# A change to a kernel

A Trainium2 kernel in raw Bass. Each change is traced through the code before it is run; then its result is given, and at the end why.

## The inputs

From the reference program:

~~~python
D_MODEL = 1024
BATCH = 1
SEQ = 256
DEPTH = 1
CHUNK = 64
Q_BLOCK = 2 * CHUNK
HEAD_DIM = 64
CONV_CH = 256
CONV_W = 3
SB_HEADS = 6
FOX_HEADS = 6
SB_DIM = SB_HEADS * HEAD_DIM
FOX_DIM = FOX_HEADS * HEAD_DIM
D_MIX = CONV_CH + SB_DIM + FOX_DIM
D_IN = 3 * CONV_CH + 3 * SB_DIM + 3 * FOX_DIM + FOX_HEADS
N_MOD = 6
N_EXPERTS = 32
TOP_K = 4
D_EXPERT = D_MODEL
SWIGLU_ALPHA = 1.702
SWIGLU_LIMIT = 7.0
EPS = 1e-6
DEPTH_2 = 2
CTX_LEN = 256
GRID_W = 64
NA_HEADS = 6
NA_WIN_ROWS = 8
NA_WIN_COLS = 16
GLA_HEADS = 4
GLA_DK = 32
GLA_DV = 64
GLA_RANK = 16
GLA_GATE_NORM = 16.0
GLA_CHUNK = 64
GQA_Q_HEADS = 6
GQA_KV_HEADS = 2
GQA_REP = GQA_Q_HEADS // GQA_KV_HEADS
Q_BLOCK_2 = 128
ROPE_THETA = 10000.0
ROPE_AXIS_PAIRS = HEAD_DIM // 4
FFN_HIDDEN = ((8 * D_MODEL + 3 * 256 - 1) // (3 * 256)) * 256
NA_W = NA_HEADS * HEAD_DIM
GLA_KW = GLA_HEADS * GLA_DK
GLA_VW = GLA_HEADS * GLA_DV
GQA_QW = GQA_Q_HEADS * HEAD_DIM
GQA_KVW = GQA_KV_HEADS * HEAD_DIM
LN_EPS = 1e-5
def setup_inputs(seed=0):
    out = dict(first_inputs(seed))
    for name, value in second_inputs(seed + 1).items():
        if name != "x":
            out[name + "_2"] = value
    return out
def setup_inputs(seed=0):
    import zlib
    import numpy as np
    out = dict(_drawn_inputs(seed))
    spreads = {}
    factors = {'sb_q_g': 5.863,
     'sb_k_g': 6.691,
     'fox_q_g': 6.221,
     'fox_k_g': 4.97,
     'router_b': 3.468,
     'b_mlp1': 8.0,
     'b_mlp2': 8.0,
     'ctx_2': 4.228,
     'b_ada_2': 5.556,
     'na_rpb_2': 64.0,
     'gla_wa2_2': 6.472,
     'gla_ba_2': 45.082,
     'gla_norm_w_2': 8.0,
     'gqa_qnorm_w_2': 8.0,
     'gqa_knorm_w_2': 8.0}
    for name, (base, spread) in spreads.items():
        noise = np.random.default_rng([zlib.crc32(name.encode()), seed]).standard_normal(out[name].shape)
        drawn = base * np.exp(spread * noise) if base else spread * noise
        out[name] = jnp.asarray(drawn.astype(out[name].dtype))
    for name, factor in factors.items():
        out[name] = (out[name] * factor).astype(out[name].dtype)
    return out
~~~

## The kernel

This version passes the check below. Parts that the changes do not touch are left out, as marked.

~~~python
from contextlib import ExitStack, contextmanager
import numpy as np
import concourse.bass as bass
from concourse import mybir
F32 = mybir.dt.float32
F32R = mybir.dt.float32r
U32 = mybir.dt.uint32
I32 = mybir.dt.int32
ALU = mybir.AluOpType
ACT = mybir.ActivationFunctionType
AX_X = mybir.AxisListType.X
P = 128
D = 1024
KC = D // P
S = 256
HD = 64
HEADS = 6
CONV = 256
EXPERTS = 32
# ... lines 20 to 22 left out
LAYERS = 2
GH, GDK, GDV = 4, 32, 64
# ... lines 25 to 30 stand in the diff
EPS_RMS = 1e-6
EPS_LN = 1e-5
ALPHA = (2.0 * LAYERS) ** 0.25
# ... lines 34 to 39 stand in the diff
CW = 256
MODS = 6 * D // CW
# ... lines 42 to 48 left out
def shape_tables():
    i = np.arange(P)
    f = np.float32
    t = {
# ... lines 53 to 55 left out
        "ones": np.ones((P, 256), f),
        "fold": (i[:, None] % 32 == np.arange(2)[None, :]).astype(f),
        "halves": (i[:, None] // 64 == i[None, :] // 64).astype(f),
# ... lines 59 to 68 stand in the diff
    strict = i[None, :] < i[:, None]
    t["causal"] = np.concatenate([z, np.where(causal, 0, NEG)], 1).astype(f)
    t["strictneg"] = np.concatenate([z, np.where(strict, 0, NEG)], 1).astype(f)
# ... lines 72 to 95 left out
    return np.concatenate(list(t.values()), axis=1)
def pack(parts):
    at, where = 0, {}
# ... lines 99 to 101 left out
    return np.ascontiguousarray(np.concatenate(list(parts.values()), axis=1)), where
# ... lines 103 to 142 left out
        self.sem, self.base, self.count = sem, 0, 0
    def one(self):
        self.count += 1
        return 1
    def at(self, n):
        return self.base + n
class Builder:
    def __init__(self, nc, dram, where):
        self.nc, self.dram, self.where = nc, dram, where
        self.ctx = ExitStack()
        self.counters = []
        self.names = {}
    def sb(self, name, shape, dt=F32, ctx=None):
        self.names[name] = self.names.get(name, 0) + 1
        if self.names[name] > 1:
            name += f"_{self.names[name]}"
        return (ctx or self.ctx).enter_context(self.nc.sbuf_tensor(name, shape, dt))
    def counter(self, name):
        s = Counter(self.ctx.enter_context(self.nc.semaphore(name)))
        self.counters.append(s)
        return s
# ... lines 164 to 170 left out
        at, n = self.where[name]
        return self.vecs[:, at:at + n]
    def tab(self, name):
        at, n = self.twhere[name]
        return self.tables[:, at:at + n]
    def allocate(self):
        nc = self.nc
        self.bank = [self.ctx.enter_context(nc.psum_tensor(f"bank{i}", [P, 512], F32)) for i in range(8)]
        self.ring = self.sb("ring", [P, SLOTS, KC, CW])
        self.landed = [self.ctx.enter_context(nc.semaphore(f"landed{i}")) for i in range(SLOTS)]
# ... lines 181 to 188 left out
        self.pe_ready = self.counter("pe_ready")
        self.dve_ready = self.counter("dve_ready")
# ... lines 191 to 236 left out
        self.n_moe = len(plan)
# ... lines 238 to 257 left out
        self.free_at = []
# ... lines 259 to 261 left out
    def refill(self, sp, chunks):
        end = min(self.next_issue + chunks, self.issue_end)
        for n in range(self.next_issue, end):
            if n >= SLOTS:
                counter, value = self.free_at[n - SLOTS]
# ... lines 267 to 270 left out
    def plan_use(self, groups, whole=()):
        v, split, first = self.sums_ready.count, self.lo_ready.count, self.next_use
# ... lines 273 to 282 left out
    def plan_side(self, sides, bias, nv):
# ... lines 284 to 286 left out
        first = self.next_use
# ... lines 288 to 291 left out
        return dict(first=first, x0=x0, chunks=x1 - x0, bias=bias, nv=nv)
# ... lines 293 to 306 left out
    def side_step(self, pe, side, step):
        x, quarter = step // 4, step % 4
        nv, n = side["nv"], side["first"] + x
        w, landed = self.slot(n)
# ... lines 311 to 321 left out
        pe.wait_ge(self.rows_taken.sem, self.rows_taken.at(side["chunks"]))
        self.side_turn(side, side["chunks"] - 1).then_inc(self.rows_turned.sem, self.rows_turned.one())
# ... lines 324 to 334 left out
    def slot(self, n):
# ... lines 336 to 339 left out
    def split_high(self, act, bufs, first, x):
        depth = bufs[0].shape[1]
        kn, width = self.shape[first + x]
        src, landed = self.slot(first + x)
# ... lines 344 to 348 left out
    def split_low(self, dve, bufs, first, x, nth):
        depth = bufs[0].shape[1]
        kn, width = self.shape[first + x]
        src, _ = self.slot(first + x)
# ... lines 353 to 363 left out
            def _(sp):
                self.load(sp, self.vecs[:, :], self.dram["vecs"])
                self.load(sp, self.tables[:, :], self.dram["tables"])
                self.load(sp, self.res[:, :, 0:S], self.dram["x"])
                self.load(sp, self.res[:, :, S:2 * S], self.dram["ctx"])
                self.refill(sp, SLOTS)
                sp.wait_ge(self.loaded, self.n_loaded)
    def modulation(self, bias, chunks):
        nc = self.nc
        nv, c, pair = 1, self.cond[:, :, 0:1], self.cond_pair[:, :, 0:2]
        src, src_pair = (self.vec(x).rearrange("p (k v) -> p k v", k=KC) for x in ("c", "cc"))
        out = self.bank[7][:, 0:48 * nv].rearrange("p (i v) -> p i v", v=nv)
        n = self.plan_use([1] * chunks, whole=range(chunks))
        with ExitStack() as ctx, self.stage() as block:
            line = self.sb("mod_line", [P, chunks * CW], ctx=ctx)
            @block.gpsimd
            def _(pool):
                nc.gpsimd.memset(self.cond[:, :, :], 0.0).then_inc(self.pool_ready.sem, self.pool_ready.one())
                nc.gpsimd.memset(self.cond_pair[:, :, :], 0.0).then_inc(self.pool_ready.sem, self.pool_ready.one())
            @block.scalar
            def _(act):
                act.wait_ge(self.pool_ready.sem, self.pool_ready.at(2))
                nc.scalar.activation(c, src, ACT.Sigmoid).then_inc(self.act_ready.sem, self.act_ready.one())
                nc.scalar.activation(pair, src_pair, ACT.Sigmoid).then_inc(self.act_ready.sem, self.act_ready.one())
                for i in range(chunks):
                    act.wait_ge(self.sums_ready.sem, self.sums_ready.at(i + 1))
                    nc.scalar.copy(line[:, i * CW:(i + 1) * CW], self.bank[i % 4][:, 0:CW])\
                        .then_inc(self.sums_taken.sem, self.sums_taken.one())
            @block.vector
            def _(dve):
                dve.wait_ge(self.act_ready.sem, self.act_ready.at(1))
                nc.vector.tensor_tensor(c, c, src, ALU.mult).then_inc(self.dve_ready.sem, self.dve_ready.one())
                dve.wait_ge(self.act_ready.sem, self.act_ready.at(2))
                nc.vector.tensor_tensor(pair, pair, src_pair, ALU.mult)
                dve.wait_ge(self.pe_ready.sem, self.pe_ready.at(1))
# ... lines 399 to 402 left out
            def _(pe):
                pe.wait_ge(self.dve_ready.sem, self.dve_ready.at(1))
                for i in range(chunks + 1):
                    if i < chunks:
                        w, landed = self.slot(n + i)
                        pe.wait_ge(self.landed[(n + i) % SLOTS], landed)
# ... lines 409 to 416 left out
                mm.then_inc(self.pe_ready.sem, self.pe_ready.one())
# ... lines 418 to 428 stand in the diff
                    nc.vector.tensor_tensor(self.h[:, k, S:2 * S], self.res[:, k, 0:S],
# ... lines 430 to 434 left out
                dve.wait_ge(self.pe_ready.sem, self.pe_ready.at(1))
# ... lines 436 to 443 left out
            def _(pe):
                for k in range(KC):
                    pe.wait_ge(self.dve_ready.sem, self.dve_ready.at(k + 1))
                    mm = nc.tensor.matmul(total, self.tab("ones")[:, 0:P], self.h[:, k, S:2 * S],
                                          start=(k == 0), stop=(k == KC - 1))
                mm.then_inc(self.pe_ready.sem, self.pe_ready.one())
# ... lines 450 to 472 left out
    def project(self, layout, width, tok, feat):
        nc = self.nc
        tokens = lambda part: part[3] if len(part) > 3 else width
        tiles = lambda part: tokens(part) // P if part[1] == "tok" else 1
        chunks = len(layout)
# ... lines 478 to 489 left out
        with ExitStack() as ctx, self.stage() as block:
# ... lines 491 to 493 left out
            def _(pe):
                at = -1
                for g, (i, (c0, c1), kind, place, t, n_tok) in enumerate(groups()):
                    if i != at:
# ... lines 498 to 501 left out
                        else:
                            w, landed = self.slot(n + i)
# ... lines 504 to 540 left out
            def _(dve):
                for i in nth:
                    self.split_low(dve, bufs, n, i, nth[i])
                    if i == 0:
                        self.input_low(dve, x, width)
            @block.sync
            def _(sp):
                self.refill(sp, chunks)
# ... lines 549 to 558 left out
                        mm = nc.tensor.transpose(self.bank[g % 8][0:rows, P * b:P * b + P], src, self.tab("ident"))
                    mm.then_inc(self.pe_ready.sem, self.pe_ready.one())
            @block.scalar
            def _(act):
                for g in range(0, len(jobs), 2):
                    sources, rows, dst = jobs[g]
                    act.wait_ge(self.pe_ready.sem, self.pe_ready.at(g + 1))
                    nc.scalar.copy(dst, self.bank[g % 8][0:rows, 0:P * len(sources)])\
                        .then_inc(self.act_ready.sem, self.act_ready.one())
            @block.vector
            def _(dve):
                for g in range(1, len(jobs), 2):
                    sources, rows, dst = jobs[g]
                    dve.wait_ge(self.pe_ready.sem, self.pe_ready.at(g + 1))
                    nc.vector.tensor_copy(dst, self.bank[g % 8][0:rows, 0:P * len(sources)])\
                        .then_inc(self.dve_ready.sem, self.dve_ready.one())
    def attention(self, units, name, side=None):
        nc = self.nc
        count = len(units)
        ident = self.tab("ident")
# ... lines 579 to 626 left out
                def _(sp):
                    self.refill(sp, side["chunks"])
# ... lines 629 to 731 left out
            def _(act):
                for i in range(4):
                    self.split_high(act, bufs, n, i)
                    if i == 0:
                        self.input_high(act, x, width)
# ... lines 737 to 755 left out
            def _(sp):
                self.refill(sp, 4)
    def first_block(self):
# ... lines 759 to 761 left out
        with ExitStack() as ctx:
# ... lines 763 to 791 left out
            self.transposes([([ytok[:, t, P * (2 * i + c):P * (2 * i + c) + P] for c in range(2) for t in range(2)], P,
# ... lines 793 to 799 stand in the diff
        sq = self.sb("b1_sq", [P, 768], ctx=ctx)
# ... lines 801 to 804 left out
        side = self.plan_side(SIDES1["conv"], "b_ada", 1)
# ... lines 806 to 809 left out
        with self.stage() as block:
            @block.gpsimd
            def _(pool):
# ... lines 813 to 829 left out
                pool.wait_ge(self.pe_ready.sem, self.pe_ready.at(1))
# ... lines 831 to 834 left out
            def _(sp):
                self.refill(sp, side["chunks"])
# ... lines 837 to 925 left out
    def group_norm(self):
        nc = self.nc
        with ExitStack() as ctx, self.stage() as block:
# ... lines 929 to 947 left out
            def _(pe):
                for c in range(4):
                    pe.wait_ge(self.dve_ready.sem, self.dve_ready.at(c + 1))
                    nc.tensor.matmul(self.bank[c][:, :], self.tab("halves"),
                                                       sq[:, 2 * c:2 * c + 2, :], start=True, stop=True)\
                                                           .then_inc(self.pe_ready.sem, self.pe_ready.one())
# ... lines 954 to 962 left out
    def experts(self):
        with ExitStack() as ctx:
# ... lines 965 to 967 left out
            self.item_place = self.sb("moe_item_place", [P, 2, ITEMW], ctx=ctx)
            self.item_gate = self.sb("moe_item_gate", [P, 2, ITEMW], ctx=ctx)
            self.item_row = self.sb("moe_item_row", [P, ITEMW], ctx=ctx)
# ... lines 971 to 979 stand in the diff
        top = self.sb("rt_top", [P, 2, 8], ctx=ctx)
# ... lines 981 to 986 left out
        chosen = self.sb("rt_chosen", [P, 2, EXPERTS], ctx=ctx)
        chosen_t = self.sb("rt_chosen_t", [EXPERTS, S], ctx=ctx)
        place_t = self.sb("rt_place_t", [EXPERTS, S], ctx=ctx)
# ... lines 990 to 995 stand in the diff
        raw = self.bank[0][:, 0:2 * EXPERTS].rearrange("p (t e) -> p t e", e=EXPERTS)
# ... lines 997 to 1002 stand in the diff
        items = self.tab("iota")[0:EXPERTS, :]
        upto, ones = self.tab("upto"), self.tab("ones")
        pieces = [(t, half) for t in range(2) for half in range(2)]
        side = self.plan_side((0, FRONT2), "b_ada0", 2)
        with self.stage() as block:
            @block.sync
# ... lines 1009 to 1014 stand in the diff
                for t in range(2):
# ... lines 1016 to 1018 left out
                mm.then_inc(self.pe_ready.sem, self.pe_ready.one())
# ... lines 1020 to 1029 left out
                    mm = nc.tensor.transpose(self.bank[1][0:EXPERTS, P * t:P * t + P], comb[:, t, :], self.tab("ident"))
                mm.then_inc(self.pe_ready.sem, self.pe_ready.one())
                pe.wait_ge(self.dve_ready.sem, self.dve_ready.at(3))
                nc.tensor.matmul(among[:, 0:P], chosen[:, 0, :], upto, start=True, stop=True)
# ... lines 1034 to 1047 stand in the diff
                    nc.tensor.matmul(tables[:, 0, t, 0:ITEMW], ones[0:EXPERTS, 0:P], less[:, :], start=False, stop=True)
                    nc.tensor.matmul(tables[:, 1, t, 0:ITEMW], comb_t[:, c], owns[:, :], start=True, stop=True)
                nc.tensor.matmul(ids, self.tab("line")[0:EXPERTS, :], owns[:, :], start=True, stop=True)
                nc.tensor.matmul(used, ones[0:EXPERTS, 0:1], owns[:, :], start=True, stop=True)
                nc.tensor.matmul(first_rows, self.tab("line4")[0:EXPERTS, :], owns[:, :], start=True, stop=True)\
                    .then_inc(self.pe_ready.sem, self.pe_ready.one())
# ... lines 1054 to 1057 left out
            def _(dve):
# ... lines 1059 to 1061 left out
                dve.wait_ge(self.pe_ready.sem, self.pe_ready.at(1))
# ... lines 1063 to 1095 left out
                dve.wait_ge(self.pe_ready.sem, self.pe_ready.at(2))
                nc.vector.tensor_scalar(chosen_t[:, :], self.bank[1][0:EXPERTS, 0:S], 0.0, None, ALU.is_gt)\
# ... lines 1098 to 1125 stand in the diff
                nc.vector.reduce_sum(pairs[:, :], used.rearrange("p (i two) -> p two i", two=2)[:, 0, :], AX_X)\
                    .then_inc(step.sem, step.one())
# ... lines 1128 to 1144 left out
    def mixture(self, comb_t, b2, ctx):
# ... lines 1146 to 1155 stand in the diff
        y = self.sb("moe_y", [PAIR, D], ctx=ctx)
        back = self.sb("moe_back", [PAIR, S], ctx=ctx)
        sel = self.sb("moe_sel", [P, 2, PAIR], ctx=ctx)
# ... lines 1159 to 1165 stand in the diff
        halves_done = self.counter("moe_halves_done")
# ... lines 1167 to 1173 stand in the diff
            @block.tensor
            def _(pe):
# ... lines 1176 to 1183 left out
                def free(i, at):
                    pe.wait_ge(turned_taken.sem, i * products + (4 + at))
                def turn_hidden(i, q, half):
                    pe.wait_ge(hidden.sem, i * 4 + (q + 1))
                    for j in range(2):
# ... lines 1189 to 1195 stand in the diff
                            pe.wait_ge(landed[j % slots], i * 32 + 16 * (j // slots + 1))
# ... lines 1197 to 1212 stand in the diff
                                         skip_group_check=True)
                for d in range(KC):
                    mm = nc.tensor.matmul(acc(d), b2[:, P * d:P * d + P], comb_t[:, :], start=(d % 2 == 0), stop=False,
                                          skip_group_check=True)
                    if d < slots // 2:
                        mm.then_inc(halves_done.sem, 1)
                pe.wait_ge(sel_ready.sem, 1)
                for g in range(4):
# ... lines 1221 to 1235 stand in the diff
                    for g in range(4):
# ... lines 1237 to 1239 left out
                    for t in range(2):
                        mm = nc.tensor.transpose(misc(1)[:, P * t:P * t + P], gated[:, t, :], ident)
# ... lines 1242 to 1253 stand in the diff
                def take(dst, half):
# ... lines 1255 to 1262 left out
                with act.Fori(0, n) as i:
                    sigmoid(i, 0)
                    for q in range(3):
                        sigmoid(i, q + 1)
                        act.wait_ge(turned.sem, i * products + (4 + q + 1))
                        take(hid[:, 2 * q:2 * q + 2, :], q % 2)
                    for g in range(4):
                        act.wait_ge(turned.sem, i * products + (4 + 3 + g + 1))
                        take(x[:, 2 * g:2 * g + 2, :], 1 - g % 2)
                    act.wait_ge(turned.sem, i * products + (4 + 8))
                    take(back[:, :].rearrange("p (k c) -> p k c", k=2), 1)
                    act.wait_ge(turned.sem, i * products + (4 + 9))
                    take(hid[:, 6:8, :], 0)
                    for c in range(2):
                        act.wait_ge(halves_done.sem, i * 12 + (6 + 8 + 2 * c + 2))
                        nc.scalar.copy(y[:, 512 * c:512 * c + 512], out[4 + c][:, :]).then_inc(y_taken.sem, 1)
# ... lines 1279 to 1306 stand in the diff
                        dve.wait_ge(halves_done.sem, i * 12 + (6 + 2 * q + 2))
                        nc.vector.tensor_scalar(g, u[:, 0, :], SWIGLU_LIMIT, None, ALU.min).then_inc(glus.sem, 1)
# ... lines 1309 to 1338 stand in the diff
            def _(dve):
                for d in range(KC):
                    nc.vector.scalar_tensor_tensor(self.res[:, d, 0:S], acc(d), self.mod[:, 5, d, 0:1],
                                                   self.res[:, d, 0:S], ALU.mult, ALU.add)
# ... lines 1343 to 1367 left out
                    mm = nc.tensor.matmul(total, self.tab("ones")[:, 0:P], self.res[:, k, 0:width],
                                          start=(k == 0), stop=(k == KC - 1))
# ... lines 1370 to 1372 left out
                    mm = nc.tensor.matmul(spread, self.tab("ones")[:, 0:P], self.h[:, k, 0:width],
                                          start=(k == 0), stop=(k == KC - 1))
# ... lines 1375 to 1407 left out
    def feed_forward(self, width, vectors):
        nc = self.nc
        fp = FC // PARTS
        with ExitStack() as ctx:
            hid = [self.sb(f"ff_hid_{part}", [P, fp, width], F32R, ctx=ctx) for part in ("hi", "lo")]
# ... lines 1413 to 1473 left out
                    def _(sp):
                        self.refill(sp, fp)
# ... lines 1476 to 1491 left out
                    def _(act):
                        for m in range(at + 1, min(at + outs + 1, total)):
                            self.split_high(act, bufs, n, m)
# ... lines 1495 to 1508 left out
                    def _(sp):
                        self.refill(sp, outs)
# ... lines 1511 to 1514 left out
            def _(sp):
                self.load(sp, bias[:, :, :, :], self.dram["na_bias"][l])
                sp.wait_ge(self.loaded, self.n_loaded)
            @block.vector
            def _(dve):
                dve.wait_ge(self.loaded, self.n_loaded)
                mask = self.tab("colneg").unsqueeze(1).to_broadcast([P, HEADS * 4, 64])
                for t in range(2):
                    v = bias[:, t, :, :].rearrange("p h (r c) -> p (h r) c", c=64)
                    nc.vector.tensor_tensor(v, v, mask, ALU.add)
    def linear_and_norms(self, tok, vz, tiles, asking, l):
        nc = self.nc
        side = self.plan_side(SIDES[l]["norms"], f"b_ada{l}", 2)
# ... lines 1528 to 1543 left out
            def _(pe):
                for step in range(4 * side["chunks"]):
                    self.side_step(pe, side, step)
                self.side_last(pe, side)
            @block.sync
            def _(sp):
                self.refill(sp, side["chunks"])
# ... lines 1551 to 1630 left out
                def _(sp):
                    self.load(sp, levels[:, :, :, :].rearrange("p e m t -> p (e m t)"), self.dram["levels"])
                    sp.wait_ge(self.pool_ready.sem, self.pool_ready.at(1))
                    for e in range(2):
                        self.load(sp, wa[16 * e:16 * e + 16, e, :], self.dram["gla_wa2_2"][l, e])
                    sp.wait_ge(self.loaded, self.n_loaded)
                @block.gpsimd
                def _(pool):
                    nc.gpsimd.memset(wa[:, :, :], 0.0).then_inc(self.pool_ready.sem, self.pool_ready.one())
                    nc.gpsimd.memset(cum[:, :, :, 0:1], 0.0).then_inc(self.pool_ready.sem, self.pool_ready.one())
                    pool.wait_ge(self.pool_ready.sem, self.pool_ready.at(2))
                @block.tensor
                def _(pe):
                    pe.wait_ge(self.loaded, self.n_loaded)
                    for e in range(2):
                        mm = nc.tensor.matmul(self.bank[e][:, :], wa[:, e, :], lr, start=True, stop=True)
                    mm.then_inc(self.pe_ready.sem, self.pe_ready.one())
                @block.scalar
                def _(act):
                    act.wait_ge(self.dve_ready.sem, self.dve_ready.at(1))
                    nc.scalar.activation(tmp[:, :, :], tmp[:, :, :], ACT.Exp, scale=-1.0)\
                        .then_inc(self.act_step.sem, self.act_step.one())
                    act.wait_ge(self.act_step.sem, self.act_step.count)
                    nc.scalar.activation(tmp[:, :, :], tmp[:, :, :], ACT.Ln, bias=1.0)\
                        .then_inc(self.act_ready.sem, self.act_ready.one())
# ... lines 1656 to 1678 left out
                            nc.vector.tensor_tensor_scan(cum[:, e, s, 1:S + 1], self.tab("ones"),
                                                                  gate[:, e, S * s:S * s + S], 0.0, ALU.mult, ALU.add)\
# ... lines 1681 to 1685 left out
                    def _(sp):
                        self.refill(sp, side["chunks"])
# ... lines 1688 to 1710 left out
                def _(act):
                    act.wait_ge(self.dve_ready.sem, self.dve_ready.at(1))
                    nc.scalar.activation(tmp[:, :, 0:S], tmp[:, :, 0:S], ACT.Exp)\
                        .then_inc(self.act_ready.sem, self.act_ready.one())
                    for x in range(side["chunks"] if side else 0):
                        self.side_copy(act, nc.scalar.copy, side, x)
# ... lines 1717 to 1740 left out
        side = self.plan_side(SIDES[l][f"stream{s}"], f"b_ada{l}", 2)
        early = 8
# ... lines 1743 to 1851 left out
                def _(sp):
                    self.refill(sp, side["chunks"])
# ... lines 1854 to 1964 left out
            def _(sp):
                self.load(sp, self.dram["out"], self.res[:, :, 0:S])
                sp.wait_ge(self.loaded, self.n_loaded)
# ... lines 1968 to 1991 left out
    dram = {n: nc.dram_tensor(f"in_{n}", a.shape, mybir.dt.from_np(a.dtype), kind="ExternalInput").ap()
            for n, a in arrays.items()}
# ... lines 1994 to 1998 left out
~~~

## The check

Each version is built for the chip and then run in the instruction-level simulator with its race detector on. The run must end, and the outputs must be finite and agree with the reference within bounds. A version can fail by a data race, a semaphore race, a deadlock, NaN or inf, wrong values, a read of memory that it has not written, or a refusal by the build. The simulator fills memory that was never written with NaN and refuses most reads of bytes that still belong to an earlier tile.

## Change 1, to the kernel above

~~~diff
--- before.py
+++ after.py
@@ -25,6 +25,7 @@
 KV_HEADS = 2
 PLACES = 64
 PAIR = 2 * PLACES
+WIDE, FIXED, UNEVEN = 96, 2, 4
 ITEMS = EXPERTS + TOPK * S // PLACES
 ITEMW = ITEMS + ITEMS % 2 + 2
 LEVELS = (128, 64, 32, 16, 8, 4, 2, 1)
@@ -34,6 +35,8 @@
 NEG = -1e30
 SWIGLU_LIMIT = 7.0
 SWIGLU_ALPHA = 1.702
+MOE_SLOTS, SHARED = 12, 4
+MORE = MOE_SLOTS - 4
 PARTS = 2
 PIECES = ((0, 6), (6, 11))
 SLOTS = 4
@@ -59,10 +62,12 @@
         "headmask": ((i[:, None] // GDK == np.arange(GH)[None, :]) * GDK ** -0.5).astype(f),
         "headdiag": (i[:, None] // GDK == np.arange(GH * GDV)[None, :] // GDV).astype(f),
         "iota": np.tile(np.arange(ITEMW, dtype=f), (P, 1)),
-        "places": np.tile(np.arange(1, PLACES + 1, dtype=f), (P, 1)),
+        "places": np.tile(np.arange(1, WIDE + 1, dtype=f), (P, 1)),
         "line": i.astype(f)[:, None],
         "line4": np.tile(4 * i.astype(f)[:, None], (1, P)),
-        "quarter": np.repeat((i[:, None] - np.arange(4)[None, :]).astype(f), PLACES, axis=1),
+        "quarter": (i[:, None] - np.arange(4)[None, :]).astype(f),
+        "byrank": np.stack([31 - i + 20000 * (i < FIXED), -32 * (i < FIXED) + 64, np.select([i == 0, i == 1], [0, -1], -2)],
+                           1).astype(f),
     }
     z = np.zeros((P, P), f)
     causal = i[None, :] <= i[:, None]
@@ -418,11 +423,15 @@
             @block.sync
             def _(sp):
                 self.refill(sp, chunks)
-    def rms_modulate(self, gain, shift, scale):
+    def rms_modulate(self, gain, shift, scale, ahead=None):
         nc = self.nc
         total = self.bank[0][:, 0:S]
         rstd = self.stat[:, 0, 0:S]
         with self.stage() as block:
+            if ahead:
+                @block.sync
+                def _(sp):
+                    ahead(sp)
             @block.vector
             def _(dve):
                 for k in range(KC):
@@ -793,7 +802,6 @@
                               self.h[:, 2 + 2 * i:4 + 2 * i, 0:S]) for i in range(3)])
             self.group_norm()
         self.out_project(S, 1, False)
-        self.rms_modulate("norm2_g", 3, 4)
         self.experts()
     def conv_and_gates(self, tok, conv, vpad, ctx):
         nc = self.nc
@@ -971,9 +979,27 @@
             self.item_expert = self.sb("moe_item_expert", [1, ITEMW], I32, ctx=ctx)
             self.n_pairs = self.sb("moe_n_pairs", [1, 1], I32, ctx=ctx)
             self.turned_h = self.sb("moe_turned_h", [P, 2, D], ctx=ctx)
+            self.moe_more = self.sb("moe_ring", [P, MORE, KC, CW], ctx=ctx)
+            self.moe_landed = [self.counter(f"moe_landed{i}").sem for i in range(MOE_SLOTS)]
+            own = lambda j: SHARED <= j % MOE_SLOTS < SHARED + SLOTS
+            early = [j for j in range(MOE_SLOTS) if not own(j)]
+            self.rms_modulate("norm2_g", 3, 4, lambda sp: [self.moe_load(sp, j, j % 2) for j in early])
             with ExitStack() as inner:
                 self.route(comb, comb_t, b2, inner)
             self.mixture(comb_t, b2, ctx)
+    def moe_piece(self, j):
+        x = j % MOE_SLOTS
+        if SHARED <= x < SHARED + SLOTS:
+            at = self.ring[:, x - SHARED, :, :]
+        else:
+            at = self.moe_more[:, x if x < SHARED else x - SLOTS, :, :]
+        return at.rearrange("p a b -> p (a b)").rearrange("p (k c) -> p k c", k=4)
+    def moe_load(self, sp, j, expert):
+        o, h = j // 4, j // 2 % 2
+        name, c = ("w_mlp1", o) if o < 4 else ("w_mlp2", o - 4)
+        w = self.dram[name][0].rearrange("e (c p) n -> e p c n", p=P)
+        src = w[bass.ds(expert, 1), :, 4 * h:4 * h + 4, 512 * c:512 * c + 512]
+        sp.dma_start(self.moe_piece(j), src.rearrange("e p c n -> (e p) c n")).then_inc(self.moe_landed[j % MOE_SLOTS], 16)
     def route(self, comb, comb_t, b2, ctx):
         nc = self.nc
         lg = self.sb("rt_lg", [P, 2, EXPERTS], ctx=ctx)
@@ -990,6 +1016,12 @@
         n_own = self.sb("rt_n_own", [EXPERTS, 1], ctx=ctx)
         after = self.sb("rt_after", [EXPERTS, 1], ctx=ctx)
         begin = self.sb("rt_begin", [EXPERTS, 1], ctx=ctx)
+        key = self.sb("rt_key", [EXPERTS, 1], ctx=ctx)
+        keys = self.sb("rt_keys", [EXPERTS, EXPERTS], ctx=ctx)
+        above = self.sb("rt_above", [EXPERTS, EXPERTS], ctx=ctx)
+        rank, slot, cap, small, spare = (self.sb(f"rt_{n}", [EXPERTS, 1], ctx=ctx)
+                                         for n in ("rank", "slot", "cap", "small", "spare"))
+        seat = self.sb("rt_seat", [EXPERTS, ITEMW], ctx=ctx)
         owns = self.sb("rt_owns", [EXPERTS, ITEMW], ctx=ctx)
         less = self.sb("rt_less", [EXPERTS, ITEMW], ctx=ctx)
         pairs = self.sb("rt_pairs", [1, 1], ctx=ctx)
@@ -997,6 +1029,8 @@
         rw = self.vec("router_w").rearrange("p (k e) -> p k e", e=EXPERTS)
         among = self.bank[2][0:EXPERTS, 0:S]
         ends = self.bank[2][0:EXPERTS, S:S + 1]
+        key_rows = self.bank[2][0:EXPERTS, S + 32:S + 32 + EXPERTS]
+        byrank = self.tab("byrank")[0:EXPERTS, :]
         tables = self.bank[3][:, 0:256].rearrange("p (a t i) -> p a t i", a=2, t=2)
         ids, used = self.bank[3][0:1, 256:256 + ITEMW], self.bank[3][0:1, 320:320 + ITEMW]
         first_rows = self.bank[3][:, 384:384 + ITEMW]
@@ -1009,6 +1043,10 @@
             def _(sp):
                 self.load(sp, b2[:, :], self.dram["b_mlp2"][0])
                 self.refill(sp, side["chunks"])
+                for j in range(SHARED, SHARED + SLOTS):
+                    counter, value = self.free_at[self.n_moe - SLOTS + j - SHARED]
+                    sp.wait_ge(counter.sem, value)
+                    self.moe_load(sp, j, j % 2)
                 sp.wait_ge(self.loaded, self.n_loaded)
             @block.tensor
             def _(pe):
@@ -1034,14 +1072,19 @@
                 nc.tensor.matmul(among[:, P:S], chosen[:, 0, :], ones[:, 0:P], start=True, stop=False)
                 nc.tensor.matmul(among[:, P:S], chosen[:, 1, :], upto, start=False, stop=True)\
                     .then_inc(self.pe_ready.sem, self.pe_ready.one())
-                for step in range(12, 15):
+                for step in range(12, 14):
                     self.side_step(pe, side, step)
                 pe.wait_ge(self.dve_ready.sem, self.dve_ready.at(4))
+                nc.tensor.matmul(key_rows, ones[0:EXPERTS, 0:EXPERTS], keys[:, :], start=True, stop=True)\
+                    .then_inc(self.pe_ready.sem, self.pe_ready.one())
+                for step in range(14, 15):
+                    self.side_step(pe, side, step)
+                pe.wait_ge(self.dve_ready.sem, self.dve_ready.at(5))
                 nc.tensor.matmul(ends, upto[0:EXPERTS, 0:EXPERTS], n_own[:, :], start=True, stop=True)\
                     .then_inc(self.pe_ready.sem, self.pe_ready.one())
                 for step in range(15, 18):
                     self.side_step(pe, side, step)
-                pe.wait_ge(self.dve_ready.sem, self.dve_ready.at(5))
+                pe.wait_ge(self.dve_ready.sem, self.dve_ready.at(6))
                 for t in range(2):
                     c = slice(P * t, P * t + P)
                     nc.tensor.matmul(tables[:, 0, t, 0:ITEMW], place_t[:, c], owns[:, :], start=True, stop=False)
@@ -1098,28 +1141,41 @@
                     .then_inc(step.sem, step.one())
                 nc.vector.tensor_copy(comb_t[:, :], self.bank[1][0:EXPERTS, 0:S]).then_inc(step.sem, step.one())
                 dve.wait_ge(self.pe_ready.sem, self.pe_ready.at(3))
-                nc.vector.tensor_scalar(n_own[:, :], among[:, S - 1:S], 0.5, None, ALU.is_gt).then_inc(step.sem, step.one())
-                dve.wait_ge(step.sem, step.count)
+                def then(op):
+                    op.then_inc(step.sem, step.one())
+                    dve.wait_ge(step.sem, step.count)
+                count = among[:, S - 1:S]
+                then(nc.vector.scalar_tensor_tensor(key[:, :], count, 32.0, byrank[:, 0:1], ALU.mult, ALU.add))
+                nc.vector.tensor_scalar(keys[:, :], self.tab("ident")[0:EXPERTS, 0:EXPERTS], key[:, :], None, ALU.mult)\
+                    .then_inc(self.dve_ready.sem, self.dve_ready.one())
+                nc.vector.tensor_tensor(place_t[:, :], among, chosen_t[:, :], ALU.mult)
+                dve.wait_ge(self.pe_ready.sem, self.pe_ready.at(4))
+                then(nc.vector.tensor_scalar(above[:, :], key_rows, key[:, :], None, ALU.is_gt))
+                then(nc.vector.reduce_sum(rank[:, :], above[:, :], AX_X))
+                nc.vector.tensor_scalar(cap[:, :], rank[:, :], FIXED + UNEVEN - 0.5, 32.0, ALU.is_lt, ALU.mult)
+                nc.vector.tensor_scalar(slot[:, :], rank[:, :], -2.0, 2.0 * EXPERTS + 3, ALU.mult, ALU.add)
+                then(nc.vector.tensor_scalar(small[:, :], rank[:, :], EXPERTS - UNEVEN - 0.5, -32.0, ALU.is_gt, ALU.mult))
+                then(nc.vector.scalar_tensor_tensor(cap[:, :], cap[:, :], byrank[:, 1:2], small[:, :], ALU.add, ALU.add))
+                then(nc.vector.tensor_tensor(spare[:, :], count, cap[:, :], ALU.subtract))
+                then(nc.vector.tensor_scalar(n_own[:, :], spare[:, :], 0.5, None, ALU.is_gt))
                 for full in range(PLACES, S, PLACES):
-                    nc.vector.scalar_tensor_tensor(n_own[:, :], among[:, S - 1:S], full + 0.5, n_own[:, :],
-                                                   ALU.is_gt, ALU.add).then_inc(step.sem, step.one())
-                    dve.wait_ge(step.sem, step.count)
-                nc.vector.tensor_tensor(place_t[:, :], among, chosen_t[:, :], ALU.mult)\
+                    op = nc.vector.scalar_tensor_tensor(n_own[:, :], spare[:, :], full + 0.5, n_own[:, :], ALU.is_gt, ALU.add)
+                    if full + PLACES < S:
+                        then(op)
+                op.then_inc(self.dve_ready.sem, self.dve_ready.one())
+                then(nc.vector.scalar_tensor_tensor(slot[:, :], rank[:, :], 2.0, slot[:, :], ALU.mult, ALU.min))
+                then(nc.vector.tensor_tensor(slot[:, :], slot[:, :], byrank[:, 2:3], ALU.add))
+                nc.vector.tensor_scalar(seat[:, :], items, slot[:, :], None, ALU.is_equal)
+                dve.wait_ge(self.pe_ready.sem, self.pe_ready.at(5))
+                nc.vector.tensor_scalar(after[:, :], ends, float(EXPERTS), None, ALU.add)
+                then(nc.vector.scalar_tensor_tensor(begin[:, :], ends, float(EXPERTS), n_own[:, :], ALU.add, ALU.subtract))
+                nc.vector.tensor_scalar(owns[:, :], items, begin[:, :], None, ALU.is_ge)
+                then(nc.vector.tensor_scalar(less[:, :], items, begin[:, :], -float(PLACES), ALU.subtract, ALU.mult))
+                then(nc.vector.scalar_tensor_tensor(owns[:, :], items, after[:, :], owns[:, :], ALU.is_lt, ALU.mult))
+                nc.vector.scalar_tensor_tensor(less[:, :], less[:, :], cap[:, :], owns[:, :], ALU.subtract, ALU.mult)
+                nc.vector.tensor_tensor(owns[:, :], owns[:, :], seat[:, :], ALU.add)\
                     .then_inc(self.dve_ready.sem, self.dve_ready.one())
-                dve.wait_ge(self.pe_ready.sem, self.pe_ready.at(4))
-                nc.vector.tensor_copy(after[:, :], ends).then_inc(step.sem, step.one())
-                nc.vector.tensor_tensor(begin[:, :], ends, n_own[:, :], ALU.subtract).then_inc(step.sem, step.one())
-                dve.wait_ge(step.sem, step.count)
-                nc.vector.tensor_scalar(owns[:, :], items, begin[:, :], None, ALU.is_ge).then_inc(step.sem, step.one())
-                nc.vector.tensor_scalar(less[:, :], items, begin[:, :], -float(PLACES), ALU.subtract, ALU.mult)\
-                    .then_inc(step.sem, step.one())
-                dve.wait_ge(step.sem, step.count)
-                nc.vector.scalar_tensor_tensor(owns[:, :], items, after[:, :], owns[:, :], ALU.is_lt, ALU.mult)\
-                    .then_inc(step.sem, step.one())
-                dve.wait_ge(step.sem, step.count)
-                nc.vector.tensor_tensor(less[:, :], less[:, :], owns[:, :], ALU.mult)\
-                    .then_inc(self.dve_ready.sem, self.dve_ready.one())
-                dve.wait_ge(self.pe_ready.sem, self.pe_ready.at(5))
+                dve.wait_ge(self.pe_ready.sem, self.pe_ready.at(6))
                 nc.vector.tensor_copy(self.item_gate[:, :, :], tables[:, 1, :, 0:ITEMW])
                 nc.vector.tensor_copy(self.item_expert[:, :], ids)
                 nc.vector.tensor_copy(self.item_row[:, :], first_rows)
@@ -1146,10 +1202,10 @@
         nc = self.nc
         assert self.n_moe % SLOTS == 0 and self.n_moe == self.next_use
         self.issue_end = len(self.plan)
-        slots, chunks, products = 12, 24, 9
-        more = self.sb("moe_ring", [P, slots - SLOTS, KC, CW], ctx=ctx)
-        piece = lambda j: (self.ring[:, j % slots, :, :] if j % slots < SLOTS else more[:, j % slots - SLOTS, :, :])\
-            .rearrange("p a b -> p (a b)").rearrange("p (k c) -> p k c", k=4)
+        slots, chunks, products = MOE_SLOTS, 24, 9
+        even, uneven = ((0, 64, 0), (64, 64, 1)), ((0, 32, 0), (32, 32, 0), (64, 32, 0), (96, 32, 1))
+        sides = {even: ((0, PLACES), (PLACES, PLACES)), uneven: ((0, WIDE), (WIDE, PAIR - WIDE))}
+        last_uneven = FIXED // 2 + UNEVEN - 1
         x = self.sb("moe_x", [P, KC, PAIR], ctx=ctx)
         hid = self.sb("moe_hid", [P, KC, PAIR], ctx=ctx)
         glu, lin, sig, act_out = (self.sb(f"moe_{n}", [P, 2, 256], ctx=ctx) for n in ("glu", "lin", "sig", "act"))
@@ -1159,7 +1215,7 @@
         gated = self.sb("moe_gated", [P, 2, PAIR], ctx=ctx)
         row_of = self.sb("moe_row_of", [P, 4, PAIR], ctx=ctx)
         ident, b1 = self.tab("ident"), self.vec("b_mlp1")
-        quarter_of = self.tab("quarter").rearrange("p (q c) -> p q c", q=4)
+        quarter_of = self.tab("quarter").unsqueeze(2)
         acc = lambda d: self.bank[4 + d // 2][:, S * (d % 2):S * (d % 2) + S]
         out = [self.bank[o % 2] for o in range(6)]
         misc = lambda half: self.bank[2 + half][:, 0:S]
@@ -1167,7 +1223,7 @@
         glus, lins, mults, sigs = (self.counter(f"moe_{n}") for n in ("glus", "lins", "mults", "sigs"))
         hidden, turned, turned_taken = (self.counter(f"moe_{n}") for n in ("hidden", "turned_now", "turned_taken"))
         y_taken, sel_ready, rows_ready = (self.counter(f"moe_{n}") for n in ("y_taken", "sel_ready", "rows_ready"))
-        landed = [self.counter(f"moe_landed{i}").sem for i in range(slots)]
+        landed = self.moe_landed
         trips = lambda eng: eng.value_load(self.n_pairs[0:1, 0:1], min_val=1, max_val=ITEMS // 2)
         expert_of = lambda eng, i: eng.value_load(self.item_expert[0:1, bass.ds(i, 1)], min_val=0, max_val=EXPERTS - 1)
         with self.stage() as block:
@@ -1189,7 +1245,7 @@
                         mm = nc.tensor.transpose(misc(half)[:, PAIR * j:PAIR * j + PAIR],
                                                  act_out[:, q % 2, P * j:P * j + P], ident)
                     mm.then_inc(turned.sem, 1)
-                def pieces_of(i, o, lhs):
+                def pieces_of(i, tiles, o, lhs):
                     for h in range(2):
                         for m in range(2):
                             j = 4 * o + 2 * h + m
@@ -1197,16 +1253,15 @@
                         for k in range(4 * h, 4 * h + 4):
                             if o >= 4 and k == 6:
                                 free(i, 9)
-                            for m in range(2):
-                                mm = nc.tensor.matmul(out[o][PLACES * m:PLACES * m + PLACES, :],
-                                                      lhs[:, k, PLACES * m:PLACES * m + PLACES],
-                                                      piece(4 * o + 2 * h + m)[:, k % 4, :],
+                            for c, n_cols, m in tiles:
+                                mm = nc.tensor.matmul(out[o][c:c + n_cols, :], lhs[:, k, c:c + n_cols],
+                                                      self.moe_piece(4 * o + 2 * h + m)[:, k % 4, :],
                                                       start=(o >= 4 and k == 0), stop=(k == KC - 1),
                                                       skip_group_check=True)
                         mm.then_inc(halves_done.sem, 1)
-                def first(i, q):
+                def first(i, tiles, q):
                     nc.tensor.matmul(out[q][:, :], row_of[:, q, :], b1, start=True, stop=False, skip_group_check=True)
-                    pieces_of(i, q, x)
+                    pieces_of(i, tiles, q, x)
                 def put_back(half):
                     for d in range(4 * half, 4 * half + 4):
                         nc.tensor.matmul(acc(d), y[:, P * d:P * d + P], back[:, :], start=False, stop=False,
@@ -1221,15 +1276,15 @@
                     if g >= 2:
                         pe.wait_ge(turned_taken.sem, g - 1)
                     gather(g, 1 - g % 2)
-                with pe.Fori(0, n) as i:
+                def pair(i, tiles):
                     pe.wait_ge(rows_ready.sem, i + 1)
                     free(i, 0)
-                    first(i, 0)
-                    first(i, 1)
+                    first(i, tiles, 0)
+                    first(i, tiles, 1)
                     turn_hidden(i, 0, 0)
-                    first(i, 2)
+                    first(i, tiles, 2)
                     turn_hidden(i, 1, 1)
-                    first(i, 3)
+                    first(i, tiles, 3)
                     free(i, 1)
                     turn_hidden(i, 2, 0)
                     pe.wait_ge(sel_ready.sem, i + 2)
@@ -1242,12 +1297,18 @@
                     mm.then_inc(turned.sem, 1)
                     free(i, 7)
                     turn_hidden(i, 3, 0)
-                    pieces_of(i, 4, hid)
-                    pieces_of(i, 5, hid)
+                    pieces_of(i, tiles, 4, hid)
+                    pieces_of(i, tiles, 5, hid)
                     pe.wait_ge(y_taken.sem, i * 2 + 1)
                     put_back(0)
                     pe.wait_ge(y_taken.sem, i * 2 + 2)
                     put_back(1)
+                for i in range(FIXED // 2):
+                    pair(i, even)
+                with pe.Fori(FIXED // 2, last_uneven + 1) as i:
+                    pair(i, uneven)
+                with pe.Fori(last_uneven + 1, n) as i:
+                    pair(i, even)
             @block.scalar
             def _(act):
                 n = trips(act)
@@ -1279,28 +1340,27 @@
             @block.vector
             def _(dve):
                 n = trips(dve)
-                def select(i):
-                    for m in range(2):
+                def select(i, tiles):
+                    for m, (c, n_places) in enumerate(sides[tiles]):
                         for t in range(2):
-                            mm = nc.vector.tensor_scalar(sel[:, t, PLACES * m:PLACES * m + PLACES], self.tab("places"),
+                            mm = nc.vector.tensor_scalar(sel[:, t, c:c + n_places], self.tab("places")[:, 0:n_places],
                                                          self.item_place[:, t, bass.ds(i * 2 + m, 1)], None,
                                                          ALU.is_equal)
                     mm.then_inc(sel_ready.sem, 1)
-                def select_gated(i):
-                    for m in range(2):
+                def select_gated(i, tiles):
+                    for m, (c, n_places) in enumerate(sides[tiles]):
                         for t in range(2):
-                            nc.vector.tensor_scalar(gated[:, t, PLACES * m:PLACES * m + PLACES], self.tab("places"),
+                            nc.vector.tensor_scalar(gated[:, t, c:c + n_places], self.tab("places")[:, 0:n_places],
                                                     self.item_place[:, t, bass.ds(i * 2 + m, 1)],
                                                     self.item_gate[:, t, bass.ds(i * 2 + m, 1)],
                                                     ALU.is_equal, ALU.mult)
-                def bias_rows(i):
-                    for m in range(2):
-                        mm = nc.vector.tensor_scalar(row_of[:, :, PLACES * m:PLACES * m + PLACES], quarter_of,
+                def bias_rows(i, tiles):
+                    for m, (c, n_places) in enumerate(sides[tiles]):
+                        mm = nc.vector.tensor_scalar(row_of[:, :, c:c + n_places],
+                                                     quarter_of.to_broadcast([P, 4, n_places]),
                                                      self.item_row[:, bass.ds(i * 2 + m, 1)], None, ALU.is_equal)
                     mm.then_inc(rows_ready.sem, 1)
-                select(0)
-                bias_rows(0)
-                with dve.Fori(0, n) as i:
+                def pair(i, tiles, tiles_next):
                     for q in range(4):
                         u = out[q][:, :].rearrange("p (c two) -> p two c", two=2)
                         g, l, s = glu[:, q % 2, :], lin[:, q % 2, :], sig[:, q % 2, :]
@@ -1309,30 +1369,39 @@
                         nc.vector.tensor_scalar(l, u[:, 1, :], SWIGLU_LIMIT + 1, 1 - SWIGLU_LIMIT, ALU.min, ALU.max)\
                             .then_inc(lins.sem, 1)
                         if q == 0:
-                            select_gated(i)
-                            select(i + 1)
+                            select_gated(i, tiles)
+                            select(i + 1, tiles_next)
                         dve.wait_ge(lins.sem, i * 4 + (q + 1))
                         nc.vector.tensor_tensor(l, l, g, ALU.mult).then_inc(mults.sem, 1)
                         if q == 3:
-                            bias_rows(i + 1)
+                            bias_rows(i + 1, tiles_next)
                         dve.wait_ge(mults.sem, i * 4 + (q + 1))
                         dve.wait_ge(sigs.sem, i * 4 + (q + 1))
                         nc.vector.tensor_tensor(act_out[:, q % 2, :], l, s, ALU.mult).then_inc(hidden.sem, 1)
                     dve.wait_ge(hidden.sem, i * 4 + 4)
+                select(0, even)
+                bias_rows(0, even)
+                for i in range(FIXED // 2):
+                    pair(i, even, uneven if i == FIXED // 2 - 1 else even)
+                with dve.Fori(FIXED // 2, last_uneven) as i:
+                    pair(i, uneven, uneven)
+                pair(last_uneven, uneven, even)
+                with dve.Fori(last_uneven + 1, n) as i:
+                    pair(i, even, even)
             @block.sync
             def _(sp):
-                w1 = self.dram["w_mlp1"][0].rearrange("e (c p) n -> e p c n", p=P)
-                w2 = self.dram["w_mlp2"][0].rearrange("e (c p) n -> e p c n", p=P)
                 n = trips(sp)
-                with sp.Fori(0, n) as i:
+                for i in range(FIXED // 2):
+                    for j in range(chunks):
+                        if i > 0 or j >= slots:
+                            sp.wait_ge(halves_done.sem, i * 12 + (j // 2 + 1))
+                            self.moe_load(sp, j, 2 * i + j % 2)
+                with sp.Fori(FIXED // 2, n) as i:
                     e = [expert_of(sp, i * 2 + m) for m in range(2)]
                     for j in range(chunks):
-                        o, h, m = j // 4, j // 2 % 2, j % 2
-                        w, c = (w1, o) if o < 4 else (w2, o - 4)
                         sp.wait_ge(halves_done.sem, i * 12 + (j // 2 + 1))
-                        src = w[bass.ds(e[m], 1), :, 4 * h:4 * h + 4, 512 * c:512 * c + 512]
-                        sp.dma_start(piece(j), src.rearrange("e p c n -> (e p) c n")).then_inc(landed[j % slots], 16)
-                sp.wait_ge(halves_done.sem, n * 12 + 2)
+                        self.moe_load(sp, j, e[j % 2])
+                sp.wait_ge(halves_done.sem, n * 12 + (SHARED + SLOTS) // 2)
                 self.refill(sp, SLOTS)
         with self.stage() as block:
             @block.vector
~~~

### Trace

1. The diff, in order.
- Constants: WIDE=96, FIXED=2, UNEVEN=4, MOE_SLOTS=12, SHARED=4, MORE=8.
- Tables: "places" becomes 96 wide, "quarter" 4 wide, and "byrank" is new with 3 columns.
- `rms_modulate` gains an SP block that runs `ahead`. The call moves into `experts`, after `moe_ring` and the 12 `moe_landed` semaphores are made.
- `moe_piece` and `moe_load`: pieces 4..7 mod 12 use `self.ring`, the rest `self.moe_more`.
- `route`: new tiles key, keys, above, rank, slot, cap, small, spare and seat. `key_rows` is placed in bank 2. SP gains four loads. PE gains one product, so the pe_ready and dve_ready numbers shift. The DVE sequence is rewritten.
- `mixture`: column tiles for even and uneven pairs, loops split at 1, 4 and 5, pair 0 loaded for fixed experts 0 and 1, and a last wait of n*12+4.

2. Early loads. j = 0..3 and 8..11 go to moe_more[0..3] and [4..7], eight distinct places. They are issued in the norm stage, before `inner` exists, into a buffer held until the mixture ends. Each of those semaphores receives 16, and PE waits on `i*32 + 16*(j//slots+1)` = 16 for i=0, j<12. The body of `stage` is left out, so whether it touches semaphores is unseen.

3. Loads into the shared ring. j=4 waits on `free_at[n_moe - 4]`. `n_moe % SLOTS == 0` is asserted, so that chunk lived in ring slot 0, which is piece 4's place. j=7 matches slot 3. The refill precedes these waits, so PE's side steps can get their chunks. No cycle shows.

4. Ring reuse in the mixture. Six increments come from the `acc` products. Pair 0, j=12 waits for 7, which is six plus the first half of `first(0,0)`; that half read pieces 0 and 1. Pair 1, j=0 waits for 13 = 6+7, and the seventh half read pieces 12 and 13, the places of 0 and 1. j=23 of pair 0 waits for 12, the sixth half, pieces 10 and 11. At the end, ring places were last read as j=16..19, halves 9 and 10, giving 6+12(n-1)+10 = 12n+4, and the new wait is `(SHARED + SLOTS) // 2` = 4. That count agrees.

5. Loops. PE runs pair 0, then 1..4, then 5..n-1. DVE runs 0, then 1..3, then 4, then 5..n-1. ACT still runs 0..n-1. Can n be below 5? The seats fill 32 items when slots are distinct, so n is at least 16. `tiles_next` is uneven after pair 0 and after 3, and even after 4, matching PE.

6. Uneven products. Outputs start at 0, 32, 64, 96 with 32 columns each, legal column tiles. Columns 0..95 use m=0 and 96..127 use m=1; `sides` splits at 96 alike. For o<4 the 128-row bias product starts the bank. For o>=4 each tile starts its own quadrant at k=0, so no tile clears another's bits. `quarter` [P,4,1] broadcast to n_places gives p-q compared with 4e, as before.

7. Caps and slots. Ranks 2..5 of ordinary experts get 64+32=96, ranks 28..31 get 32, and fixed experts 32+32=64. Ordinary slot is min(2r, 67-2r)-2: r=2 gives 2, r=31 gives 3, r=5 gives 8, r=28 gives 9, r=16 gives 30, r=17 gives 31. All of 2..31 are covered once. Pairs 1..4 are therefore 96+32.

8. The fixed experts. Is rank 0 always expert 0? Keys are 32*count+20031 and 32*count+20030. With count0 >= count1 the ranks are 0 and 1, slots 0 and 2-1=1. With count1 > count0 expert 1 takes rank 0 and slot -1, and expert 0 takes slot 2, where rank 2 already sits. Expert 1 would lose its seat and item 2 would mix two experts. Nothing printed prevents this; whether it happens depends on the drawn counts, which cannot be formed here. It stays a possible wrong-value fault.

9. Overflow items. begin = ends+32-n_own, after = ends+32, and less = (-(item-begin)*64-cap)*owns. Place minus cap minus 64 per later item is right, and seats carry less=0 because `seat` is added after `less` is formed. The `less` write and the `owns` write both read the old owns; the adding op comes second. Previous owns was waited for through `then`.

10. Route handshakes. dve_ready 4 is on `keys`, 5 on the last n_own op, 6 on the final owns. pe_ready 4 is key_rows, 5 ends, 6 the tables. Numbers pair up. `rank`, `cap`, `small`, `slot` are each covered by a `then` before use; the unmarked cap and slot writes precede a waited op on the in-order queue.

11. Bank 2 during the new exchange. `keys` carries `.then_inc(self.dve_ready.sem, ...)`, the fourth. The next DVE instruction is `nc.vector.tensor_tensor(place_t[:, :], among, chosen_t[:, :], ALU.mult)`, reading bank 2, partitions 0..31, columns 0..255. PE does `pe.wait_ge(self.dve_ready.sem, self.dve_ready.at(4))` and then writes `key_rows` = bank 2, partitions 0..31, columns 288..319. Does anything order that write after the read? The increment belongs to the instruction before the read. DVE's following wait for pe_ready 4 holds only later DVE work, and PE waits for nothing else but its own side steps 12 and 13. So there is no edge.

12. Do disjoint columns save it? The Trainium skill's PSUM page says a collision is by bank and 32-partition quadrant, disjoint columns included, and must be guarded by semaphore. In the old code the fourth increment sat on the `place_t` op, after the last read of `among`, so PE's next write to bank 2 came after it. The move of the increment to `keys` lost that order.

13. Other bank 2 uses. `spare` reads count after pe_ready 4 and before dve_ready 5, so `ends` is written later. `after` and `begin` read `ends` after pe_ready 5, and PE's next products apart from its side steps go to bank 3. Only the place_t read is open.

14. Weighing. The unordered pair on bank 2 exists whatever the data and is met in the routing stage. The slot fault of step 8 needs count1 > count0 and would show only in the outputs. The loads, ring waits and loop splits hold. The forecast is a PSUM bank conflict between the `place_t` read and the `key_rows` product.

Verdict before the run: it fails with a data race (chance of passing: 30 in 100).

### Result

The version failed with a data race.

~~~text
PsumBankConflict: PSUM bank conflict (core 0): PE WRITE(bank2) and the earlier DVE READ(bank2) both use PSUM bank 2, partitions 0-31, and nothing orders them: the earlier instruction is DVE instruction #260 and engine PE is only synchronized with DVE instructions through #259.
Prior Instruction I-3038 : DVE TensorTensor out=[dt.float32@rt_place_t_set:[[256, 32], [1, 256]]] in=[dt.float32@bank2_set:[[512, 32], [1, 256]], dt.float32@rt_chosen_t_set:[[256, 32], [1, 256]]] op=AluOpType.mult 
Current Instruction I-2925 :  PE Matmult wait:S[dve_ready]>=59 out=[dt.float32@bank2_set+288:[[512, 32], [1, 32]]] in=[dt.float32@rt_keys_set:[[32, 32], [1, 32]], dt.float32@tables_set+384:[[2400, 32], [1, 32]]] start_tensor_calc=True stop_tensor_calc=True tile_size=(32, 32) tile_position=(0, 0)  update:S[pe_ready]++1
~~~

## Trying a fix

Step 11 found it: I-3038, DVE #260, is the `place_t` read of bank 2. I-2925 is the `key_rows` product at columns 288 to 319, whose wait for `dve_ready` 59 covers DVE only through #259, `keys`. The read must precede the increment.

~~~diff
--- before.py
+++ after.py
@@ -1147,7 +1147,7 @@
                 count = among[:, S - 1:S]
                 then(nc.vector.scalar_tensor_tensor(key[:, :], count, 32.0, byrank[:, 0:1], ALU.mult, ALU.add))
+                nc.vector.tensor_tensor(place_t[:, :], among, chosen_t[:, :], ALU.mult)
                 nc.vector.tensor_scalar(keys[:, :], self.tab("ident")[0:EXPERTS, 0:EXPERTS], key[:, :], None, ALU.mult)\
                     .then_inc(self.dve_ready.sem, self.dve_ready.one())
-                nc.vector.tensor_tensor(place_t[:, :], among, chosen_t[:, :], ALU.mult)
                 dve.wait_ge(self.pe_ready.sem, self.pe_ready.at(4))
                 then(nc.vector.tensor_scalar(above[:, :], key_rows, key[:, :], None, ALU.is_gt))
~~~

With `place_t` ahead of `keys`, the fourth `dve_ready` increment covers both, so `key_rows` is written after the read. The `then` on `key` still covers `chosen_t`, and no count or allocation changes. Later bank 2 writes already wait for `dve_ready` 5. The remaining risk is step 8: if expert 1 has more tokens than expert 0, its slot becomes -1 and the outputs are wrong. The mixture has also not been reached yet. Chance of passing: 69 in 100.

The patched version gave wrong values.

~~~text
output 0 (1, 256, 1024): relative error 1.330e-01 (under 2e-2 is asked for); farthest at (0, 3, 420): -3.1227195262908936 for -0.7304028868675232
~~~

### A second try, on top of the first

The bank conflict is gone: the first cause and patch held, and a second fault that the conflict hid now shows. The message gives only relative error 0.133 and the farthest value. The likely source is step 8. `20000 * (i < FIXED)` lifts experts 0 and 1 equally, so their keys differ by one plus 32 times the count difference. When expert 1 has more tokens it takes rank 0 and slot 0 - 1 = -1, and expert 0 takes rank 1 and slot 2, the seat of rank 2. Items 0 and 1 are then empty, while the mixture still runs pair 0 on experts 0 and 1 through `moe_load`, and item 2 sums two experts' places and gates. The repair must make expert 0 rank 0 and expert 1 rank 1 whatever their counts; `byrank` column 0 decides that.

~~~diff
--- before.py
+++ after.py
@@ -67,5 +67,5 @@
         "line4": np.tile(4 * i.astype(f)[:, None], (1, P)),
         "quarter": (i[:, None] - np.arange(4)[None, :]).astype(f),
-        "byrank": np.stack([31 - i + 20000 * (i < FIXED), -32 * (i < FIXED) + 64, np.select([i == 0, i == 1], [0, -1], -2)],
+        "byrank": np.stack([31 - i + 10000 * np.maximum(FIXED - i, 0), -32 * (i < FIXED) + 64, np.select([i == 0, i == 1], [0, -1], -2)],
                            1).astype(f),
     }
~~~

A count adds at most 32 * 256 = 8192. Ordinary keys stay at or below 8221, expert 1 lies in 10030 to 18222, and expert 0 starts at 20031, so the bands never meet. Every expert then gets its own seat. The largest key, 28223, is no larger than before, and no shape or semaphore changes. The risk is that the drawn counts did not trigger this slip and the wrong values come from a left-out line; the size of the error fits two misrouted experts. Chance of passing: 82 in 100.

The patched version passed the check.

The run confirms both repairs together; the patched version was not run on a chip. The swap cures the bank conflict, as the first try's run showed, and the new `byrank` column cures the wrong values. The swap gives up the overlap of the `place_t` op with the `key_rows` product. Putting `key_rows` in another bank could have kept it, if that bank's accesses are ordered.

## Why change 1 failed

The deciding rule is on the Trainium skill's PSUM page: two engines collide by bank and 32-partition quadrant, disjoint columns included, and semaphores must keep them apart. Before the change the fourth increment was on the `place_t` op itself, so PE's next bank 2 write followed that read. A chip is exposed too: when the two accesses overlap in time, that page reports an error status and wrong read data.

The second fault's rule is arithmetic. The mixture loads fixed experts 0 and 1 for pair 0 in that order, so their ranks must not depend on the counts. With counts free to range from 0 to 256, the key base of each fixed expert must exceed every base that has to rank below it by more than the 8192 that a count can add.

The trace in hindsight. The forecast of a data race was right; steps 11 and 12 decided it. Step 11 names side steps 12 and 13 as PE's only other waits. The body of `side_step` is partly left out, so the printed code alone does not show that they order nothing; the message does, since PE is synchronized with DVE only through #259.

Step 8 decided the second fault and left open whether the drawn counts trigger it. The two runs settle that. With count0 >= count1 the old `byrank` already gives ranks 0 and 1, so the second patch would have changed no rank and the wrong values would have stayed. They went away, so expert 1 had more tokens than expert 0.

To carry over. When a semaphore increment moves to an earlier instruction, list the same engine's PSUM reads and writes that now follow it, and check the waiting engine's PSUM accesses after its wait against them by bank and 32-partition quadrant, not by columns. A pair that no other wait orders is a conflict.
